# A change to a kernel

A Trainium2 kernel in raw Bass. Each change is traced through the code before it is run; then its result is given, and at the end why.

## The inputs

From the reference program:

~~~python
D_MODEL = 1024
BATCH = 1
SEQ = 256
DEPTH = 2
HEAD_DIM = 64
A_HEADS = D_MODEL // 256
B_HEADS = D_MODEL // 256
C_HEADS = D_MODEL // 128
A_WIDTH = A_HEADS * HEAD_DIM
B_WIDTH = B_HEADS * HEAD_DIM
C_WIDTH = C_HEADS * HEAD_DIM
D_MIX = A_WIDTH + B_WIDTH + C_WIDTH
CHUNK = 128
LN_EPS = 1e-5
RW_DECAY_LORA = 64
RW_A_LORA = 64
RW_GATE_LORA = 128
GN_EPS = 64e-5
C_KV_GROUPS = 2
C_Q_PER_GROUP = C_HEADS // C_KV_GROUPS
C_KV_WIDTH = C_KV_GROUPS * HEAD_DIM
CMP_BLOCK = 32
CMP_STRIDE = 16
CMP_HIDDEN = 2 * HEAD_DIM
SLC_BLOCK = 64
SLC_TOPK = 16
WINDOW = 512
Q_BLOCK = 128
NEG_INF = -1e30
FORCE = 1e4
ROPE_THETA = 500000.0
ROPE_DIM = HEAD_DIM // 4
D_FF = 2816
N_EXPERTS = 8
TOP_K = 2
PLE_DIM = 256
RMS_EPS = 1e-6
N_DENSE = (DEPTH + 1) // 2
N_MOE = DEPTH // 2
A_SIZES = (A_WIDTH, A_WIDTH)
B_SIZES = (B_WIDTH, B_WIDTH, B_WIDTH, RW_DECAY_LORA, RW_A_LORA, RW_GATE_LORA)
C_SIZES = (C_WIDTH,) + (C_KV_WIDTH,) * 6 + (3 * C_HEADS,)
A_COLS = 2 * A_WIDTH
NA_HEADS = 8
def setup_inputs(seed=0):
    out = dict(first_inputs(seed))
    for name, value in second_inputs(seed + 1).items():
        if name != "x":
            out[name + "_2"] = value
    return out
def setup_inputs(seed=0):
    import zlib
    import numpy as np
    out = dict(_drawn_inputs(seed))
    spreads = {}
    factors = {'b_gate_2': 8.0,
     'final_g_2': 7.627,
     'na_rpb_2': 12.928,
     'diff_lambda_2': 5.977,
     'diff_subln_g_2': 4.792,
     'gqa_sink_2': 8.0,
     'router_b': 3.525}
    for name, (base, spread) in spreads.items():
        noise = np.random.default_rng([zlib.crc32(name.encode()), seed]).standard_normal(out[name].shape)
        drawn = base * np.exp(spread * noise) if base else spread * noise
        out[name] = __import__('jax').numpy.asarray(drawn.astype(out[name].dtype))
    for name, factor in factors.items():
        out[name] = (out[name] * factor).astype(out[name].dtype)
    return out
~~~

## The kernel

This version passes the check below. Parts that the changes do not touch are left out, as marked.

~~~python
from contextlib import ExitStack
import math
import numpy as np
import concourse.bass as bass
from concourse import mybir
F32 = mybir.dt.float32
F32R = mybir.dt.float32r
I32 = mybir.dt.int32
ACT = mybir.ActivationFunctionType
ALU = mybir.AluOpType
AX = mybir.AxisListType
P = 128
DM = 1024
SEQ = 256
NBLK = SEQ // P
KT = DM // P
# ... lines 17 to 20 left out
NE = 8
# ... lines 22 to 27 left out
SCALE = HD ** -0.5
# ... lines 29 to 44 left out
        self.sem, self.base, self.step = ctx.enter_context(nc.semaphore(name)), 0, step
    def __call__(self, n):
        return self.sem, (self.base + n) * self.step
    def advance(self, n):
        self.base += n
class Steps:
    def __init__(self, counter, names):
        self.counter, self.base, self.names, self.at = counter, counter.base, list(names), 0
        counter.advance(len(self.names))
    def mark(self, name):
        assert self.names[self.at] == name, (self.names[self.at], name)
        self.at += 1
        return self.counter.sem, 1
    def __call__(self, name):
        return self.counter.sem, self.base + self.names.index(name) + 1
# ... lines 60 to 114 left out
class WeightRing:
# ... lines 116 to 130 left out
    def load(self, sp, n, src=None):
        src = self.plan[n] if src is None else src
        sp.dma_start(self.ring[:, n % SLOTS, 0:src.shape[1]], src).then_inc(self.loaded[n % SLOTS].sem, 16)
    def stream(self, sp, name, used, stop=None):
        first, last = self.range[name]
        until = min(last + SLOTS, len(self.plan))
        if stop is not None:
            until = min(until, first + stop)
        if self.stop_at is not None:
            until = min(until, max(self.stop_at, last))
        while self.next < until:
            n = self.next
            if self.plan[n] is not None:
                if n - SLOTS >= first:
                    sp.wait_ge(*used(n - SLOTS - first))
                self.load(sp, n)
            self.next += 1
class Core:
    def __init__(self, nc, ctx, arg):
# ... lines 150 to 159 left out
        self.psum = ctx.enter_context(nc.psum_tensor("psum", [P, 8 * 512], F32))
        self.bank = [self.psum[:, 512 * i:512 * (i + 1)] for i in range(8)]
        sig = lambda name, step=1: Signal(nc, ctx, name, step)
        self.pe_step, self.act_step, self.dve_step = sig("pe_step"), sig("act_step"), sig("dve_step")
        self.dve_chain, self.act_chain = sig("dve_chain"), sig("act_chain")
        self.pool_step, self.pool_chain = sig("pool_step"), sig("pool_chain")
        self.product, self.act_stored, self.dve_stored = sig("product"), sig("act_stored"), sig("dve_stored")
# ... lines 167 to 169 left out
        self.down_half = sig("down_half")
        self.split_hi, self.split_lo, self.hid_high = sig("split_hi"), sig("split_lo"), sig("hid_high")
        self.h_added, self.norm_summed, self.norm_root = sig("h_added"), sig("norm_summed"), sig("norm_root")
# ... lines 173 to 184 left out
    def sb(self, name, shape, dt=F32):
        return self.ctx.enter_context(self.nc.sbuf_tensor(name, shape, dt))
    def tmp(self, ctx, name, shape, dt=F32):
        self.count += 1
        return ctx.enter_context(self.nc.sbuf_tensor(f"{name}_{self.count}", shape, dt))
    def c(self, name):
        at, rows, width = CONST_AT[name]
# ... lines 192 to 196 left out
def add_square(K, blk, part, n_parts, out):
    width = DM // n_parts
    K.n_sums = n_parts
    return K.nc.scalar.activation(out, K.h[:, blk, part * width:(part + 1) * width], ACT.Square, accum_out=K.sums[:, blk, part:part + 1])
# ... lines 201 to 204 left out
    K.left_square = (blk, part, n_parts)
# ... lines 206 to 217 left out
    at = 0
# ... lines 219 to 250 left out
    nc, arg, W = K.nc, K.arg, K.weights
# ... lines 252 to 292 left out
    def __init__(self, K, ctx, gain_at, cols, banks, parts=None):
        self.K, self.banks, self.parts, self.n_sums = K, banks, parts, K.n_sums
# ... lines 295 to 298 left out
        at = SEQ if self.banks[kt] in self.banks[0:kt] else 0
        return self.K.bank[self.banks[kt]][:, at:at + SEQ]
    def sum(self, v):
        K = self.K
        K.nc.vector.tensor_reduce(self.stat[:, 0, :], K.sums[:, :, 0:self.n_sums], AX.X, ALU.add).then_inc(K.norm_summed.sem, 1)
    def root(self, a):
        K = self.K
# ... lines 306 to 309 left out
        K = self.K
        v.wait_ge(*K.norm_root(1))
        link(v, K.dve_chain, K.nc.vector.reciprocal(self.stat[:, 2, :], self.stat[:, 1, :]))
        for blk in range(NBLK):
# ... lines 314 to 316 left out
        K = self.K
# ... lines 318 to 320 left out
        for blk in range(NBLK):
# ... lines 322 to 327 left out
        K = self.K
# ... lines 329 to 331 left out
        K = self.K
# ... lines 333 to 338 left out
        K = self.K
# ... lines 340 to 342 left out
        for blk in range(NBLK):
# ... lines 344 to 346 left out
        K = self.K
# ... lines 348 to 350 left out
        K = self.K
# ... lines 352 to 366 left out
    def __init__(self, K, ctx, name, used, slots=2, widths=None, tiles=None, places=None):
        self.K, self.used, self.widths, self.tiles = K, used, widths or {}, tiles or {}
# ... lines 369 to 422 left out
def dense_ffn_stage(K, name, weight, factor, gain_at, cols, at_sync=lambda sp: None, leave=False):
    nc, W = K.nc, K.weights
# ... lines 425 to 431 left out
    with ctx:
# ... lines 433 to 468 left out
        with nc.Block() as block:
# ... lines 470 to 483 left out
            def first_up(t):
# ... lines 485 to 488 left out
                def high(k, kt):
                    nc.tensor.matmul(out[k], hi[k][:, kt, :], hn[2][:, kt, :, :], start=(kt == 0), stop=(kt == KT - 1),
                                     skip_group_check=True)
                def low(k, kt):
                    return nc.tensor.matmul(out[k][:, 0:SEQ], lo[k][:, kt, :], hn[0][:, kt, :], start=False, stop=(kt == KT - 1),
                                            skip_group_check=True)
# ... lines 495 to 520 left out
            def tile_up(t, i=None):
                if i is not None or t >= 2:
                    wait(nc.tensor, hid, t - 1, TB, i)
                for k in range(2):
# ... lines 525 to 529 left out
                    for kt in range(KT):
                        nc.tensor.matmul(out, hi[:, kt, :], hn[2][:, kt, :, :], start=(kt == 0), stop=(kt == KT - 1),
                                         skip_group_check=True)
                        last = nc.tensor.matmul(out[:, 0:SEQ], lo[:, kt, :], hn[0][:, kt, :], start=False, stop=(kt == KT - 1),
                                                skip_group_check=True)
                last.then_inc(up.sem, 1)
            def tile_down(t, i=None, opens=False, closes=False):
# ... lines 537 to 542 left out
                for blk in range(NBLK):
                    order = [(j, half) for half in range(2) for j in range(3)] if closes else [(j, half) for j in range(3) for half in range(2)]
                    for j, half in order:
# ... lines 546 to 549 left out
                        if closes and j == 2:
                            last.then_inc(K.down_half.sem, 1)
# ... lines 552 to 582 left out
            def _(act):
# ... lines 584 to 591 left out
                add_square(K, blk, part, n_parts, left_out(n_parts)).then_inc(*act_done.mark("square"))
# ... lines 593 to 615 left out
                for blk in range(NBLK):
                    for half in range(2):
# ... lines 618 to 620 left out
                        act.wait_ge(*K.h_added(2 * blk + half + 1))
                        add_square(K, blk, half, 2, K.bank[4 + 2 * blk + half][:, :])
            @block.vector
            def _(v):
# ... lines 625 to 663 left out
                for blk in range(NBLK):
                    for half in range(2):
                        v.wait_ge(*K.down_half(2 * blk + half + 1))
                        part = K.h[:, blk, half * 512:(half + 1) * 512]
                        nc.vector.scalar_tensor_tensor(part, K.bank[2 * blk + half][:, :], scale[:, blk:blk + 1], part,
                                                       ALU.mult, ALU.add).then_inc(K.h_added.sem, 1)
# ... lines 670 to 681 left out
        at, view = 0, {}
# ... lines 683 to 706 left out
        self.yT = sb("yT", [P, 8, SEQ])
# ... lines 708 to 729 left out
        L = lambda ins: link(v, K.dve_chain, ins)
# ... lines 731 to 734 left out
        for part in (hi, mid, low):
# ... lines 736 to 761 left out
def project_stage(K, T, name, layer):
    nc, W = K.nc, K.weights
# ... lines 764 to 779 left out
    with ctx:
# ... lines 781 to 791 left out
        rhs, U = sb("solve_rhs", [P, 2, HD]), sb("U", [P, 2, 2, HD])
# ... lines 793 to 798 left out
        XX = held[2][:, 0:1024].rearrange("p (h t n) -> p h t n", h=2, t=2)
        NT, NX = rows_in(held[2], 2), rows_in(held[2], 3)
        zb_flat = T.zb.rearrange("p a b -> p (a b)")
        V, B = (zb_flat[:, at:at + 512].rearrange("p (c n) -> p c n", n=P) for at in (1024, 1536))
# ... lines 803 to 826 left out
        bank = K.bank
        rows_of = {"V": (vT, V[:, :, :], 3), "B": (BT, B[:, :, :], 4), "Kd": (KdT, Kd[:, :, :], 4)}
# ... lines 829 to 841 left out
        with nc.Block() as block:
# ... lines 843 to 861 left out
            def _(t):
# ... lines 863 to 867 left out
                def dense(n, half):
# ... lines 869 to 880 left out
                    if half or n == "gates":
                        last.then_inc(K.product.sem, 1)
# ... lines 883 to 959 left out
                def mixed():
# ... lines 961 to 969 left out
                    last.then_inc(K.product.sem, 1)
                def rotate(n):
# ... lines 972 to 977 left out
                    mm(out[:, :], K.c("rotate"), T.qT[:, at:at + 2, :].rearrange("p a b -> p (a b)"),
                       start=True, stop=True).then_inc(K.product.sem, 1)
                def turn_gates():
# ... lines 981 to 984 left out
                    last.then_inc(K.product.sem, 1)
                def compress_part(k):
# ... lines 987 to 998 left out
                    if k == 7:
                        last.then_inc(K.product.sem, 1)
# ... lines 1001 to 1010 left out
                def chunk_solve(c):
# ... lines 1012 to 1015 left out
                    last.then_inc(*pe.mark(("U", c)))
                def chunk_out(c):
                    t.wait_ge(*act(("U", c)))
                    if c < NRC - 1:
                        for tile, par, m in heads(c):
                            mm(s_out(tile, par), mat(Kd, m)[quad(par)], mat(V, m)[quad(par)], start=True, stop=False,
                               skip_group_check=True)
                            last = mm(s_out(tile, par), mat(B, m)[quad(par)], U[quad(par), c % 2, tile, :], start=False, stop=True,
                                      skip_group_check=True)
                        last.then_inc(*pe.mark(("S", c)))
                    for tile, par, m in heads(c):
                        mm(y_out(m, par), mat(RkT, m)[quad(par)], mat(V, m)[quad(par)], start=True, stop=False, skip_group_check=True)
                        if c:
                            mm(y_out(m, par), rT[quad(par), tile, in_chunk(c)], S_[quad(par), c % 2, tile, :],
                               start=False, stop=False, skip_group_check=True)
                        last = mm(y_out(m, par), mat(RbT, m)[quad(par)], U[quad(par), c % 2, tile, :], start=False, stop=True,
                                  skip_group_check=True)
# ... lines 1033 to 1121 left out
            def _(a):
                copy = lambda out, src: nc.scalar.activation(out, src, ACT.Copy)
                def store(n):
                    a.wait_ge(*made(n))
                    src = bank_of(n)
                    if n in zb_tile:
                        ins = copy(T.zb[:, zb_tile[n]:zb_tile[n] + 2, 1:SEQ + 1], two(src))
                    elif n in ("u", "v"):
                        ins = nc.scalar.activation((T.uT if n == "u" else T.v)[:, :, :], two(src), ACT.Gelu_apprx_tanh)
                    elif n == "kv":
                        ins = copy(kcT[:, :, :], two(src))
                    elif n == "keys":
                        ins = copy(T.qT[:, 4:8:2, :], two(src))
                    elif n == "gates":
                        a.wait_ge(*K.moved(8))
                        ins = nc.scalar.activation(gateT, src[0:24, 0:SEQ], ACT.Sigmoid)
                    else:
                        sums = src[:, 0:6 * NCMP].rearrange("p (w n) -> p w n", w=2)
                        link(a, K.act_chain, copy(by_pos[:, :], sums[:, :, 2 * NCMP]))
# ... lines 1141 to 1149 left out
                def copy_rows(n):
                    _, dst, b = rows_of[n]
                    a.wait_ge(*pe(n))
                    copy(dst, bank[b][:, :].rearrange("p (c n) -> p c n", n=P)).then_inc(*act.mark(n))
                def left_parts(i):
                    for h in halves:
                        a.wait_ge(*pe(("NX", i, h)))
                        copy(NX[:, 2 * h:2 * h + 2, :], bank[h][:, 0:SEQ].rearrange("p (c n) -> p c n", n=P)).then_inc(*act.mark(("NX", i, h)))
# ... lines 1158 to 1177 left out
                copy(g_rows, two(bank[2])).then_inc(*act.mark("g"))
# ... lines 1179 to 1193 left out
                copy(NT, bank[0][:, :].rearrange("p (c n) -> p c n", n=P)).then_inc(*act.mark("NT"))
                a.wait_ge(*pe("bonus"))
                copy(bonus[:, :], bank[4][:, 0:2 * NRC]).then_inc(*act.mark("bonus"))
# ... lines 1197 to 1211 left out
                copy(Z[:, :, :], bank[4][:, :].rearrange("p (c n) -> p c n", n=P)).then_inc(*act.mark("Z"))
                for c in chunks:
                    a.wait_ge(*pe(("U", c)))
                    copy(U[:, c % 2, :, :], bank[1][:, 0:P].rearrange("p (t d) -> p t d", d=HD)).then_inc(*act.mark(("U", c)))
# ... lines 1216 to 1238 left out
            def _(v):
# ... lines 1240 to 1255 left out
                def inverse(i, h):
                    v.wait_ge(*pe(("XNX", i, h)))
                    at = 0 if i < last_level else 1
                    old = XX[:, h, at:2, :].rearrange("p x n -> p (x n)")
                    nc.vector.tensor_tensor(old, old, bank[2 + h][:, at * SEQ:512], ALU.subtract).then_inc(*dve.mark(("X", i + 1, h)))
                def store(n):
# ... lines 1262 to 1265 left out
                    elif n == "rows":
                        ins = nc.vector.tensor_copy(T.vrows.rearrange("p w b n -> p b w n"), src[:, :].rearrange("p (b w n) -> p b w n", b=NBLK, w=2))
                    elif n == "gate_rows":
                        ins = nc.vector.tensor_copy(T.gates[:, :, :], two(src, 24))
                    elif n == "mix":
                        ins = mult(T.yT[:, 0:2, :], T.uT[:, :, :], two(src))
                    else:
# ... lines 1273 to 1276 left out
                        old = T.qT[:, at:at + 2, :]
                        new = T.qr[:, at:at + 2, :] if at < 4 else old
                        mult(rotated, two(src), over(T.sin))
                        L(mult(new, old, over(T.cos)))
# ... lines 1281 to 1422 left out
    K.product.advance(len(jobs))
# ... lines 1424 to 1430 left out
    for kt in range(4):
# ... lines 1432 to 1439 left out
def nsa_stage(K, T, layer, leave):
    nc, W = K.nc, K.weights
    name = f"w_out{layer}"
    first, _ = W.range[name]
    U, LEAD, NP, NPT = 6 * 4, 2, 3, 6
# ... lines 1445 to 1452 stand in the diff
    half = lambda t, j: t[j * HD:(j + 1) * HD]
    rows_of = lambda blk: slice(blk * P, (blk + 1) * P)
    Y = T.zb.rearrange("p a b -> p (a b)")[:, 1536:2048].rearrange("p (c n) -> p c n", n=P)
    ctx = ExitStack()
    with ctx:
        sb = lambda nm, shape: K.tmp(ctx, nm, shape)
        kcmp, vcmp = sb("kcmp", [P, 2, NCMP]), sb("vcmp", [NCMP, 2, HD])
        logit, prob, probT = sb("logit", [P, 2, 2, SEQ]), sb("prob", [P, NP, 2, SEQ]), sb("probT", [P, NPT, 4, P])
        negmax, total, coef = (sb(n, [P, U, 2]) for n in ("negmax", "total", "coef"))
# ... lines 1462 to 1470 stand in the diff
                return half(kcmp, j)[:, g, :]
            return half(T.qT, j)[:, 4 + 2 * kind_of(u) + (j != g), 0:nk]
        def query_of(u, j):
            return half(T.qT if kind_of(u) == COMPRESSED else T.qr, j)[:, pair_of(u), rows_of(blk_of(u))]
        def bias_of(u):
            nk = keys_of(u)
            if kind_of(u) == COMPRESSED:
                return K.c("cmp_mask")[:, blk_of(u) * 16:blk_of(u) * 16 + NCMP].unsqueeze(1).broadcast_to([P, 2, NCMP])
            return K.c("later_key")[:, SEQ - nk:].unsqueeze(1).broadcast_to([P, 2, nk])
        def value_of(u, kb):
            g = pair_of(u) // 2
            if kind_of(u) == COMPRESSED:
                return vcmp[:, g, :]
            return T.vrows[:, kind_of(u), kb, g * HD:(g + 1) * HD]
        def gate_of(u):
            at = 6 * pair_of(u) + (1, 2, 0)[kind_of(u)]
            return T.gates[:, blk_of(u), at:at + 4:3]
        def turned_at(u, j, kb, buf):
# ... lines 1489 to 1512 stand in the diff
                    if u:
                        t.wait_ge(*st(u))
                    else:
                        t.wait_ge(*act("vcmp"))
                    for j in range(2):
                        for kb in range(blocks_of(u)):
                            last = nc.tensor.transpose(turned_at(u, j, kb, turned_bank),
                                                       prob[:, u % NP, j, kb * P:min((kb + 1) * P, keys_of(u))], K.c("ident"))
                    last.then_inc(tu.sem, 1)
                def values(g):
                    members = range(3 * g, 3 * g + 3)
                    t.wait_ge(*st(members[-1] + 1))
                    if g:
# ... lines 1526 to 1552 stand in the diff
                        for par in PARITIES:
                            c, tile = divmod(m, 2)
                            last = mm(value_bank[quad(par), tile * SEQ + c * RC:tile * SEQ + (c + 1) * RC],
                                      Y.rearrange("p c n -> p (c n)")[quad(par), m * HD:(m + 1) * HD],
# ... lines 1557 to 1562 stand in the diff
                    last = mm(turned_bank[0:NCMP, P + g * HD:P + (g + 1) * HD], hid[:, 1, g * NCMP:(g + 1) * NCMP], T.cmp_w2[:, 1, :],
# ... lines 1564 to 1581 stand in the diff
                L = lambda ins: link(v, K.dve_chain, ins)
                def logits(u):
                    nk = keys_of(u)
                    v.wait_ge(*sc(u + 1))
# ... lines 1586 to 1592 stand in the diff
                    L(nc.vector.reciprocal(coef[:, u, :], total[:, u, :]))
                    L(nc.vector.tensor_tensor(coef[:, u, :], coef[:, u, :], gate_of(u), ALU.mult))
                    seen = K.c("cmp_seen")[:, blk_of(u) * 16:blk_of(u) * 16 + NCMP]
                    for j in range(2):
                        p, c = prob[:, u % NP, j, 0:keys_of(u)], coef[:, u, j:j + 1]
                        if kind_of(u) == COMPRESSED:
                            ins = nc.vector.scalar_tensor_tensor(p, p, c, seen, ALU.mult, ALU.mult)
# ... lines 1600 to 1608 stand in the diff
                        L(nc.vector.tensor_tensor(Y, Y, T.y_scale[:, :, :], ALU.mult))
                        L(nc.vector.reciprocal(stat[:, 0, :], stat[:, 2, :]))
                        L(nc.vector.tensor_tensor(all_m(Y), all_m(Y), stat[:, 0, :].unsqueeze(2).broadcast_to([P, 2 * NRC, HD]), ALU.mult))
                        nc.vector.tensor_tensor(Y, Y, T.y_shift[:, :, :], ALU.add).then_inc(*dve.mark("y"))
                    if s == 2:
                        v.wait_ge(*pe("y_turned"))
# ... lines 1615 to 1625 stand in the diff
                def exps(u):
                    nk = keys_of(u)
                    a.wait_ge(*lg(u + 1))
                    if u >= NP:
                        a.wait_ge(*tu(u - NP + 1))
                    for j in range(2):
                        ins = nc.scalar.activation(prob[:, u % NP, j, 0:nk], logit[:, u % 2, j, 0:nk], ACT.Exp,
                                                   bias=negmax[:, u, j:j + 1], accum_out=total[:, u, j:j + 1])
                    ins.then_inc(ex.sem, 1)
                def store_turned(u):
                    a.wait_ge(*tu(u + 1))
                    if u >= NPT:
                        a.wait_ge(*pv(group_of(u - NPT) + 1))
                    rows, kb = min(P, keys_of(u)), blocks_of(u)
                    src = turned_bank[0:rows, :].rearrange("p (j k q) -> p j k q", j=2, k=2)[:, :, 0:kb, :]
                    dst = probT[0:rows, u % NPT, :, :].rearrange("p (j k) q -> p j k q", j=2)[:, :, 0:kb, :]
# ... lines 1642 to 1648 stand in the diff
                copy(vcmp[:, :, :], turned_bank[0:NCMP, P:2 * P].rearrange("p (g d) -> p g d", g=2)).then_inc(*act.mark("vcmp"))
                for s in range(1, U + LEAD + 2):
                    if s < U:
                        exps(s)
                    if 0 <= s - LEAD < U:
                        store_turned(s - LEAD)
                    u = s - LEAD - 1
                    if 0 <= u < U and u % 3 == 2:
                        store_values(group_of(u))
                load_sqrt(K)
                for blk in range(NBLK):
                    for part in range(2):
# ... lines 1661 to 1675 stand in the diff
        self.slab = [sig(f"expert_slab{s}", 16) for s in range(SLOTS)]
        self.placed, self.weighed, self.gathered = sig("placed"), sig("weighed"), sig("gathered")
        self.x_high, self.x_low = sig("x_high"), sig("x_low")
        self.high = [sig(f"expert_high{k}") for k in range(3)]
        self.low = [sig(f"expert_low{k}") for k in range(3)]
        self.used = [sig(f"expert_used{k}") for k in range(3)]
        self.silu, self.hid, self.turned = sig("moe_silu"), sig("moe_hidden"), sig("moe_turned")
        self.hid_high, self.hid_low = sig("moe_hid_high"), sig("moe_hid_low")
        self.y_out, self.scattered, self.added = sig("y_out"), sig("scattered"), sig("added")
        self.back_turned, self.back_out = sig("back_turned"), sig("back_out")
MAX_ITEMS = NE + 3
def moe_stage(K, T, layer):
    nc, arg = K.nc, K.arg
    ctx = ExitStack()
    with ctx:
        rows = K.tmp(ctx, "hn_rows", [P, NBLK, DM])
        def first_loads(sp):
            for c in range(3):
                for k, w in enumerate(("moe_w1", "moe_w3", "moe_w2")):
# ... lines 1695 to 1708 left out
def moe_route(K, T, layer, rows, slot_of, gate_of, table, place, backT, gather, first_loads):
    nc, M = K.nc, K.moe
    ctx = ExitStack()
    with ctx:
# ... lines 1713 to 1716 left out
        lg, first, second, chosen = sb("logits", be), sb("first", be), sb("second", be), sb("chosen", [P, 1 + NBLK, NE])
# ... lines 1718 to 1722 left out
        pe = Steps(K.pe_step, [("turned", b) for b in range(4)] + ["logits", "places"])
        act = Steps(K.act_step, ["root", ("copied", 0), ("copied", 2), "exp"])
        dve = Steps(K.dve_step, ["sums", "router", ("copied", 1), ("copied", 3), "rows", "gap", "chosen"])
# ... lines 1726 to 1730 left out
        with nc.Block() as block:
# ... lines 1732 to 1771 left out
            def _(v):
# ... lines 1773 to 1791 left out
                for blk in range(NBLK):
                    L(nc.vector.scalar_tensor_tensor(lg[:, blk, :], by_expert[:, blk * NE:(blk + 1) * NE], stat[:, 0, blk:blk + 1],
                                                     T.router_b[:, :], ALU.mult, ALU.add))
                for n, hot in ((0, first), (1, second)):
                    L(nc.vector.tensor_reduce(m[:, n, :], lg[:, :, :], AX.X, ALU.max))
                    tt(hot[:, :, :], lg[:, :, :], wide(m[:, n, :]), ALU.is_equal)
# ... lines 1798 to 1800 left out
                    if n == 0:
                        L(nc.vector.scalar_tensor_tensor(lg[:, :, :], hot[:, :, :], -3e38, lg[:, :, :], ALU.mult, ALU.add))
# ... lines 1803 to 1841 left out
def moe_experts(K, slot_of, gate_of, table, place, backT, gather):
    nc, arg, W, M = K.nc, K.arg, K.weights, K.moe
# ... lines 1844 to 1850 left out
    with ctx:
# ... lines 1852 to 1861 left out
        part = lambda n, k, half: w_parts[n][:, k, half * HALF:(half + 1) * HALF]
        BACK, ADD_BANKS = K.bank[7], (5, 6, 7, 5)
        with nc.Block() as block:
# ... lines 1865 to 1892 left out
            def _(t):
# ... lines 1894 to 1897 left out
                def up(c, k, i):
                    out = K.bank[2 + c % 2][:, :]
                    for half in range(2):
                        t.wait_ge(low[k].sem, i * 2 * CH + (2 * (CH + c) + half + 1))
                        hi, lo = (part(n, k, half).rearrange("p (a b) -> p a b", b=512) for n in range(2))
                        for j in range(2):
                            kt = 4 * k + 2 * half + j
                            for m, (x, w) in enumerate(((0, hi), (0, lo), (1, hi))):
# ... lines 1906 to 1913 left out
                def down(c, i):
# ... lines 1915 to 1917 left out
                    for j in range(2):
                        t.wait_ge(low[W2].sem, i * 2 * CH + (2 * (CH + c) + j + 1))
                        for m, (x, w) in enumerate(((0, 0), (0, 1), (1, 0))):
                            for n in range(2):
                                last = nc.tensor.matmul(K.bank[n][:, :], hid_parts[x][:, j * P:(j + 1) * P],
                                                        part(w, W2, j)[:, n * 512:(n + 1) * 512], start=(c == 0 and j == 0 and m == 0),
                                                        stop=(c == LAST and j == 1 and m == 2), skip_group_check=True)
                        last.then_inc(used[W2].sem, 1)
                def scatter(i):
                    t.wait_ge(M.y_out.sem, i + 1)
                    t.wait_ge(M.back_out.sem, i + 1)
                    for n in range(4):
                        blk, half = divmod(n, 2)
                        if n == 3:
                            t.wait_ge(M.added.sem, i * 4 + 1)
# ... lines 1933 to 1935 left out
                with t.Fori(0, items) as i:
                    t.wait_ge(M.x_high.sem, i * 2 + 2)
                    t.wait_ge(M.x_low.sem, i * 2 + 2)
                    for c in range(CH):
# ... lines 1940 to 1947 left out
                        if c == 6:
                            t.wait_ge(M.weighed.sem, i + 1)
                            t.wait_ge(M.added.sem, i * 4 + 4)
# ... lines 1951 to 1959 left out
            def _(a):
# ... lines 1961 to 1973 left out
                with a.Fori(0, items) as i:
# ... lines 1975 to 1980 left out
                    nc.scalar.activation(y[:, :], K.psum[:, 0:DM], ACT.Copy).then_inc(M.y_out.sem, 1)
# ... lines 1982 to 2004 left out
                nc.scalar.activation(y[:, :], K.psum[:, 0:DM], ACT.Copy).then_inc(M.y_out.sem, 1)
                load_sqrt(K)
                for n in range(4):
                    a.wait_ge(M.added.sem, items * 4 + (n + 1))
                    add_square(K, n // 2, n % 2, 2, K.bank[n][:, :])
            @block.vector
            def _(v):
# ... lines 2012 to 2034 left out
                def add(i):
                    for n in range(4):
# ... lines 2037 to 2039 left out
                        nc.vector.tensor_tensor(to, to, K.bank[ADD_BANKS[n]][:, :], ALU.add).then_inc(M.added.sem, 1)
# ... lines 2041 to 2071 left out
def ple_stage(K, T, layer, name, at_sync=lambda sp: None):
    nc, W = K.nc, K.weights
# ... lines 2074 to 2079 left out
    with ctx:
# ... lines 2081 to 2086 left out
        pe = Steps(K.pe_step, [("proj", 0), ("proj", 1), ("gate", 0), ("gate", 1), ("proj", 2), ("proj", 3)]
                   + [("gate", i) for i in range(2, count)])
        act = Steps(K.act_step, [("gate", i) for i in every])
        dve = Steps(K.dve_step, [("mixed", i) for i in every])
        rows = lambda b: slice(b * SEQ, (b + 1) * SEQ)
        over = lambda blocks: slice(blocks[0] * SEQ, (blocks[-1] + 1) * SEQ)
        with nc.Block() as block:
            @block.sync
            def _(sp):
                at_sync(sp)
                W.stream(sp, name, lambda n: S.split(n) if n < n_slabs else pe(("proj", n_slabs - 1)))
# ... lines 2098 to 2136 left out
            def _(a):
# ... lines 2138 to 2146 left out
                def squares(i):
                    n, blocks, bank = parts[i]
                    a.wait_ge(*K.h_added(i + 1))
                    for b in blocks:
                        add_square(K, b, n, n_slabs, K.bank[bank][:, rows(b)])
# ... lines 2152 to 2161 left out
            def _(v):
# ... lines 2163 to 2168 left out
                for i, (n, blocks, bank) in enumerate(parts):
# ... lines 2170 to 2176 left out
                    nc.vector.tensor_tensor(part, part, mixed.rearrange("p (b c) -> p b c", c=SEQ), ALU.add).then_inc(K.h_added.sem, 1)
    norm.done()
    S.done()
    K.h_added.advance(count)
# ... lines 2181 to 2210 left out
MIXER_JOBS = [(kind, 0, n) for n, kind in enumerate(PROJECT_KINDS)]
# ... lines 2212 to 2216 left out
JOB_AT = {job: i for i, job in enumerate(MIXER_JOBS)}
# ... lines 2218 to 2223 left out
def mixer_stage(K, T, name, layer):
    nc, W = K.nc, K.weights
    first, _ = W.range[name]
    jobs, n_jobs, n_pieces = MIXER_JOBS, len(MIXER_JOBS), len(PIECE_OWNER)
    sc, lg, ex, nm_, tu, st, pv, ou = K.att
# ... lines 2229 to 2233 left out
    NP, NPT, NS = 2, 2, 8
    NA, DIFF, WINDOW = range(3)
    blocks = range(NBLK)
    at = lambda blk: slice(blk * P, (blk + 1) * P)
    half_of = lambda t, j: t[j * HD:(j + 1) * HD]
    kind_of = lambda u: u // 8
    blk_of = lambda u: u % 8 // 4
    pair_of = lambda u: u % 4
    ctx = ExitStack()
    with ctx:
# ... lines 2244 to 2253 left out
        yb, diff_sq = T.v[:, :, 0:512], T.v[:, :, 512:1024]
# ... lines 2255 to 2261 left out
        turned_bank, value_bank = K.bank[6], K.bank[7]
        score_banks = K.psum[:, 4 * 512:6 * 512].rearrange("p (j n) -> p j n", n=512)[:, :, 0:SEQ]
# ... lines 2264 to 2292 left out
        def bias_of(u):
            kind, blk, p = kind_of(u), blk_of(u), pair_of(u)
            if kind == NA:
                return T.bias8[:, 2 * p:2 * p + 2, (2 - 2 * blk) * 64:(6 - 2 * blk) * 64]
            if kind == DIFF:
                return T.bias4[:, p, (1 - blk) * P:(3 - blk) * P].unsqueeze(1).broadcast_to([P, 2, SEQ])
            return T.bias8[:, 2 * p:2 * p + 2, (1 - blk) * P:(3 - blk) * P]
        def rows_of(u, j, kb):
            kind, p = kind_of(u), pair_of(u)
            if kind == NA:
                return T.v[:, kb, (2 * p + j) * HD:(2 * p + j + 1) * HD]
            if kind == DIFF:
                return T.v[:, kb, 512 + p * P:512 + (p + 1) * P]
            return T.v[:, kb, 1024 + (p // 2) * HD:1024 + (p // 2 + 1) * HD]
# ... lines 2307 to 2310 left out
        with nc.Block() as block:
            @block.sync
            def _(sp):
# ... lines 2314 to 2321 left out
                sp.wait_ge(*lg(8))
# ... lines 2323 to 2325 left out
            def _(t):
# ... lines 2327 to 2337 left out
                def out_product(i, half):
# ... lines 2339 to 2343 left out
                    for blk in blocks:
                        for part in range(2):
# ... lines 2346 to 2350 left out
                            if kt == KT - 1:
                                last.then_inc(K.down_half.sem, 1)
                    if half and n < 3:
                        last.then_inc(K.product.sem, 1)
                def dense(i, half):
# ... lines 2356 to 2362 left out
                    if half == 0 and kind == "branch" and n == 0:
                        t.wait_ge(*(ou(8) if b == NA else dve("diff_low") if b == DIFF else dve("window_low")))
# ... lines 2365 to 2385 left out
                    if half:
                        last.then_inc(K.product.sem, 1)
                def scores(u):
                    if u % 8 == 0:
                        for i in ((2, 3), (8, 9), (13, 14))[kind_of(u)]:
                            t.wait_ge(*stored(i))
                    if u == 16:
                        t.wait_ge(*K.moved(2))
                    if u:
                        t.wait_ge(*lg(u))
                    for j in range(2):
                        q, k = score_of(u, j)
                        last = mm(score_banks[:, j, :], q, k, start=True, stop=True)
                    last.then_inc(sc.sem, 1)
# ... lines 2400 to 2408 left out
                def values(u):
# ... lines 2410 to 2413 left out
                    if u:
                        t.wait_ge(*ou(u))
# ... lines 2416 to 2439 left out
                for s in range(N_UNITS + 1):
# ... lines 2441 to 2450 left out
                    if s == 18:
                        t.wait_ge(*ou(s - 1))
# ... lines 2453 to 2472 left out
            def _(a):
                copy = lambda out, src: nc.scalar.activation(out, src, ACT.Copy)
                def split(i):
                    for q in pieces_by(i):
# ... lines 2477 to 2479 left out
                        if q >= PIECE_SLOTS:
                            a.wait_ge(*K.product(PIECE_OWNER[q - PIECE_SLOTS] + 1))
                        copy(high_piece(q), raw_piece(q)).then_inc(K.split_hi.sem, 1)
                def store(i):
# ... lines 2484 to 2486 left out
                    a.wait_ge(*K.product(i + 1))
                    if kind != "gate":
                        copy_out(i, copy).then_inc(K.act_stored.sem, 1)
# ... lines 2490 to 2498 left out
                def exps(u):
                    a.wait_ge(*lg(u + 1))
# ... lines 2501 to 2508 left out
                def store_turned(u):
# ... lines 2510 to 2513 left out
                    copy(probT[:, u % NPT, 0:n, :], turned_bank[:, 0:n * P].rearrange("p (n q) -> p n q", q=P)).then_inc(st.sem, 1)
                def store_values(u):
                    a.wait_ge(*pv(u + 1))
                    if kind_of(u) == DIFF:
                        copy(yb[:, blk_of(u), at(pair_of(u))], value_bank[:, 0:P]).then_inc(ou.sem, 1)
                    elif kind_of(u) == WINDOW:
                        copy(yc[:, pair_of(u), at(blk_of(u))], value_bank[:, 0:P]).then_inc(ou.sem, 1)
                    else:
                        copy(T.y_parts[0][:, pair_of(u), at(blk_of(u))], value_bank[:, 0:P]).then_inc(K.value_high.sem, 1)
                norm.root(a)
                a.wait_ge(*W.arrived(first))
                for k in range(4):
                    copy(sub(high_piece(k // 2), k), sub(raw_piece(k // 2), k)).then_inc(K.split_hi.sem, 1)
# ... lines 2527 to 2558 left out
                a.wait_ge(*K.product(JOB_AT["branch", 1, 3] + 1))
                a.wait_ge(*ou(N_UNITS))
                copy(T.y_parts[0], yc).then_inc(*act.mark("window_high"))
                for i in range(FIRST_STEP_JOB + N_UNITS + 1, n_jobs):
                    store(i - 1)
                    if i in merged_after:
                        c = merged_after[i]
                        a.wait_ge(*K.product(last_gate + 1))
                        a.wait_ge(*stored(JOB_AT["branch", 2, c]))
                        copy(merged(hn[0], c), merged(T.mergedT, c)).then_inc(*act.mark(("merged_high", c)))
                    split(i)
                load_sqrt(K)
                for blk in blocks:
                    for part in range(2):
# ... lines 2573 to 2575 left out
                        a.wait_ge(*K.h_added(2 * blk + part + 1))
                        add_square(K, blk, part, 2, K.bank[2 * blk + part][:, :])
            @block.vector
            def _(v):
# ... lines 2580 to 2585 left out
                def store(i):
# ... lines 2587 to 2589 left out
                    v.wait_ge(*K.product(i + 1))
# ... lines 2591 to 2602 left out
                def logits(u):
# ... lines 2604 to 2616 left out
                    ins.then_inc(lg.sem, 1)
# ... lines 2618 to 2632 left out
                def value_low(u):
# ... lines 2634 to 2637 left out
                    nc.vector.tensor_tensor(lo, value_bank[:, 0:P], as_f(hi), ALU.subtract).then_inc(ou.sem, 1)
                def diff_squares(u):
                    v.wait_ge(*ou(u))
                    nc.vector.tensor_tensor(diff_sq, yb, yb, ALU.mult).then_inc(*dve.mark("squares"))
# ... lines 2642 to 2707 left out
                v.wait_ge(*K.product(JOB_AT["branch", 1, 3] + 1))
# ... lines 2709 to 2718 left out
                for blk in blocks:
                    for part in range(2):
                        v.wait_ge(*K.down_half(2 * blk + part + 1))
                        old = K.h[:, blk, part * 512:(part + 1) * 512]
                        nc.vector.scalar_tensor_tensor(old, K.bank[4 + 2 * blk + part][:, :], 0.5, old,
                                                       ALU.mult, ALU.add).then_inc(K.h_added.sem, 1)
# ... lines 2725 to 2742 left out
def row_norm_stage(K, g, again, out=None):
# ... lines 2744 to 2819 left out
        K = Core(nc, ctx, arg)
# ... lines 2821 to 2828 left out
    K.const1 = K.tmp(tensors, "shape_consts1", [P, CONST_W - KEPT_W])
    T = Block1Tensors(K, tensors)
# ... lines 2831 to 2903 left out
        at, rows, width = CONST_AT[name]
# ... lines 2905 to 2918 left out
~~~

## The check

Each version is built for the chip and then run in the instruction-level simulator with its race detector on. The run must end, and the outputs must be finite and agree with the reference within bounds. A version can fail by a data race, a semaphore race, a deadlock, NaN or inf, wrong values, a read of memory that it has not written, or a refusal by the build. The simulator fills memory that was never written with NaN and refuses most reads of bytes that still belong to an earlier tile. The race detector takes semaphore waits and drains, with what follows from them, as order. Queue order serves between TensorE's matmuls and transposes, except in the row-tile case below; on another engine it does not order a compute instruction's write after an earlier compute instruction's read, whatever the distance. It also counts as data races, when nothing orders them, two engines on one PSUM bank and 32-partition quadrant, reads included; two matmuls from different row tiles of one tiling mode into one bank and quadrant; and two Pool instructions in which different Q7 cores both read or both write the same 16 partitions, the cores being counted from each operand's start partition. A wait on an engine's compute instruction covers its earlier compute instructions. Most reads of SBUF or PSUM bytes last written under another tensor's name are refused, padding included.

## Change 1, to the kernel above

~~~diff
--- before.py
+++ after.py
@@ -1445,8 +1445,8 @@
     SELECTED, WINDOWED, COMPRESSED = range(3)
     sc, lg, ex, nm_, tu, st, pv, ou = K.att
     kind_of = lambda u: u % 3
-    blk_of = lambda u: u // 3 % 2
-    pair_of = lambda u: u // 6
+    blk_of = lambda u: u // 12
+    pair_of = lambda u: u // 3 % 4
     group_of = lambda u: u // 3
     keys_of = lambda u: NCMP if kind_of(u) == COMPRESSED else (blk_of(u) + 1) * P
     blocks_of = lambda u: -(-keys_of(u) // P)
@@ -1462,9 +1462,11 @@
         hid = T.cmp_hidden
         pe = Steps(K.pe_step, ["compressed", "y_turned"])
         act = Steps(K.act_step, ["kcmp", "vcmp"])
-        dve = Steps(K.dve_step, ["y", "yb"])
+        dve = Steps(K.dve_step, ["y", "yb"] + [("added", r) for r in range(3)])
         turned_bank, value_bank = K.bank[6], K.bank[7]
-        score_banks = K.psum[:, 4 * 512:6 * 512].rearrange("p (j n) -> p j n", n=512)
+        def score_banks(u):
+            at = 2 + 2 * (u % 2)
+            return K.psum[:, at * 512:(at + 2) * 512].rearrange("p (j n) -> p j n", n=512)
         def key_of(u, j):
             g, nk = pair_of(u) // 2, keys_of(u)
             if kind_of(u) == COMPRESSED:
@@ -1489,24 +1491,24 @@
             rows = min(P, keys_of(u) - kb * P)
             col = 2 * j + kb
             return buf[0:rows, col * P:(col + 1) * P] if buf is not probT else probT[0:rows, u % NPT, col, :]
-        N_OUT = 4 * KT
-        def out_until(s):
-            return min(3 + s, 8 if s < 4 else 16 if s < 9 else 20 if s < 15 else 24 if s < 21 else 28)
+        N_ROUND, N_OUT = 8, 4 * KT
+        OUT_UNTIL = [0, 2, 3, 4, 6, 7, 8, 8, 10, 11, 13, 14, 16, 16, 18, 19, 21, 22, 24, 24, 26, 27, 28, 29, 30, 30, 30]
+        ADD_AT = {7: 0, 13: 1, 19: 2}
         with nc.Block() as block:
             @block.sync
             def _(sp):
                 W.stream(sp, f"compress{layer}", lambda n: K.product(0))
-                W.stream(sp, name, lambda n: K.product(n + 1) if n < 3 else K.down_half(2 * NBLK))
+                W.stream(sp, name, lambda n: K.down_half(4 if n < 2 else 8))
             @block.tensor
             def _(t):
                 mm = nc.tensor.matmul
                 def scores(u):
-                    if u:
-                        t.wait_ge(*lg(u))
+                    if u >= 2:
+                        t.wait_ge(*lg(u - 1))
                     if u == COMPRESSED:
                         t.wait_ge(*act("kcmp"))
                     for j in range(2):
-                        last = mm(score_banks[:, j, 0:keys_of(u)], query_of(u, j), key_of(u, j), start=True, stop=True)
+                        last = mm(score_banks(u)[:, j, 0:keys_of(u)], query_of(u, j), key_of(u, j), start=True, stop=True)
                     last.then_inc(sc.sem, 1)
                 def turn(u):
                     t.wait_ge(*nm_(u + 1))
@@ -1526,27 +1528,28 @@
                         t.wait_ge(*ou(g))
                     else:
                         t.wait_ge(*dve("yb"))
-                    for j in range(2):
-                        terms = [(u, kb) for u in members for kb in range(blocks_of(u))]
-                        for n, (u, kb) in enumerate(terms):
+                    terms = [(u, kb) for u in members for kb in range(blocks_of(u))]
+                    for n, (u, kb) in enumerate(terms):
+                        for j in range(2):
                             last = mm(value_bank[j * HD:(j + 1) * HD, 0:P], value_of(u, kb), turned_at(u, j, kb, probT),
-                                      start=(n == 0), stop=(n == len(terms) - 1))
+                                      start=(n == 0), stop=(n == len(terms) - 1), skip_group_check=True)
                     last.then_inc(pv.sem, 1)
                 def out_product(n):
-                    kt, blk, part = n // 4, n % 4 // 2, n % 2
-                    if n % 8 == 0:
+                    rnd, k, part = n // N_ROUND, n % N_ROUND // 2, n % 2
+                    blk, kt = rnd % 2, 4 * (rnd // 2) + k
+                    if n % N_ROUND == 0 and rnd:
+                        t.wait_ge(*dve(("added", rnd - 1)))
+                    if part == 0 and kt % 2 == 0 and blk == 0:
                         t.wait_ge(*W.arrived(first + kt // 2))
-                    if n == 8:
+                    if n == 4:
                         t.wait_ge(*dve("yb"))
-                    if n >= 16 and n % 4 == 0:
-                        t.wait_ge(*ou(2 * (kt - 4) + 2))
+                    if kt >= 4 and part == 0:
+                        t.wait_ge(*ou(4 * blk + kt - 4 + 1))
                     w = W.slab(first + kt // 2, DM)
-                    last = mm(K.bank[2 * blk + part][:, :], T.yT[:, kt, rows_of(blk)], w[:, kt % 2, part * 512:(part + 1) * 512],
-                              start=(kt == 0), stop=(kt == KT - 1))
-                    if kt == KT - 1:
+                    last = mm(K.bank[part][:, :], T.yT[:, kt, rows_of(blk)], w[:, kt % 2, part * 512:(part + 1) * 512],
+                              start=(k == 0), stop=(k == 3), skip_group_check=True)
+                    if k == 3:
                         last.then_inc(K.down_half.sem, 1)
-                    elif n % 8 == 7:
-                        last.then_inc(K.product.sem, 1)
                 def turn_y():
                     t.wait_ge(*dve("y"))
                     for m in range(2 * NRC):
@@ -1557,6 +1560,7 @@
                                       K.c("ident")[quad(par), quad(par)], start=True, stop=True)
                     last.then_inc(*pe.mark("y_turned"))
                 scores(0)
+                scores(1)
                 for side in range(2):
                     mm(turned_bank[side * HD:(side + 1) * HD, 0:2 * NCMP], T.cmp_w2[:, 0, :], hid[:, 0, :], start=True, stop=True)
                 for g in range(2):
@@ -1564,18 +1568,18 @@
                               start=True, stop=True)
                 last.then_inc(*pe.mark("compressed"))
                 for s in range(1, U + LEAD + 1):
-                    if s < U:
-                        scores(s)
+                    if s + 1 < U:
+                        scores(s + 1)
                     if 0 <= s - LEAD < U:
                         turn(s - LEAD)
-                    for n in range(out_until(s - 1) if s > 1 else 0, out_until(s)):
+                    for n in range(OUT_UNTIL[s - 1], OUT_UNTIL[s]):
                         out_product(n)
                     if s == 1:
                         turn_y()
                     u = s - LEAD - 1
                     if u >= 0 and u % 3 == 2:
                         values(group_of(u))
-                for n in range(N_OUT - 4, N_OUT):
+                for n in range(OUT_UNTIL[-1], N_OUT):
                     out_product(n)
             @block.vector
             def _(v):
@@ -1586,7 +1590,7 @@
                     if u >= 2:
                         v.wait_ge(*ex(u - 1))
                     out = logit[:, u % 2, :, 0:nk]
-                    L(nc.vector.scalar_tensor_tensor(out, score_banks[:, :, 0:nk], SCALE, bias_of(u), ALU.mult, ALU.add))
+                    L(nc.vector.scalar_tensor_tensor(out, score_banks(u)[:, :, 0:nk], SCALE, bias_of(u), ALU.mult, ALU.add))
                     nc.vector.tensor_reduce(negmax[:, u, :], out, AX.X, ALU.max, negate=True).then_inc(lg.sem, 1)
                 def normalize(u):
                     v.wait_ge(*ex(u + 1))
@@ -1600,9 +1604,16 @@
                         else:
                             ins = nc.vector.tensor_scalar(p, p, c, None, ALU.mult)
                     ins.then_inc(nm_.sem, 1)
+                def add_round(r, part):
+                    v.wait_ge(*K.down_half(2 * r + part + 1))
+                    old = K.h[:, r % 2, part * 512:(part + 1) * 512]
+                    return nc.vector.tensor_tensor(old, K.bank[part][:, :], old, ALU.add)
                 for s in range(U + 1):
                     if s < U:
                         logits(s)
+                    if s in ADD_AT:
+                        add_round(ADD_AT[s], 0)
+                        add_round(ADD_AT[s], 1).then_inc(*dve.mark(("added", ADD_AT[s])))
                     if s == 0:
                         stat = T.gn_stat
                         all_m = lambda t: t.rearrange("p c (t d) -> p (c t) d", d=HD)
@@ -1615,11 +1626,8 @@
                         nc.vector.tensor_copy(T.yT[:, 2:4, :], value_bank[:, :].rearrange("p (a b) -> p a b", b=SEQ)).then_inc(*dve.mark("yb"))
                     if s >= 1:
                         normalize(s - 1)
-                for blk in range(NBLK):
-                    for part in range(2):
-                        v.wait_ge(*K.down_half(2 * blk + part + 1))
-                        old = K.h[:, blk, part * 512:(part + 1) * 512]
-                        nc.vector.tensor_tensor(old, K.bank[2 * blk + part][:, :], old, ALU.add).then_inc(K.h_added.sem, 1)
+                for part in range(2):
+                    add_round(3, part).then_inc(K.h_added.sem, 1)
             @block.scalar
             def _(a):
                 copy = lambda out, src: nc.scalar.activation(out, src, ACT.Copy)
@@ -1642,7 +1650,7 @@
                     copy(dst, src).then_inc(st.sem, 1)
                 def store_values(g):
                     a.wait_ge(*pv(g + 1))
-                    copy(T.yT[:, 4 + g // 2, rows_of(g % 2)], value_bank[:, 0:P]).then_inc(ou.sem, 1)
+                    copy(T.yT[:, 4 + g % 4, rows_of(g // 4)], value_bank[:, 0:P]).then_inc(ou.sem, 1)
                 exps(0)
                 a.wait_ge(*pe("compressed"))
                 copy(kcmp[:, :, :], turned_bank[:, 0:2 * NCMP].rearrange("p (g n) -> p g n", g=2)).then_inc(*act.mark("kcmp"))
@@ -1661,15 +1669,14 @@
                         if leave and 2 * blk + part == 3:
                             leave_square(K, blk, part, 2)
                             continue
-                        a.wait_ge(*K.h_added(2 * blk + part + 1))
-                        add_square(K, blk, part, 2, K.bank[4 + 2 * blk + part][:, :])
+                        a.wait_ge(*(K.h_added(part + 1) if blk else dve(("added", 2))))
+                        add_square(K, blk, part, 2, K.bank[2 + 2 * blk + part][:, :])
     for s in (sc, lg, ex, nm_, tu, st):
         s.advance(U)
     pv.advance(U // 3)
     ou.advance(U // 3)
-    K.product.advance(3)
-    K.down_half.advance(2 * NBLK)
-    K.h_added.advance(2 * NBLK)
+    K.down_half.advance(8)
+    K.h_added.advance(2)
 class MoeSignals:
     def __init__(self, nc, ctx):
         sig = lambda name, step=1: Signal(nc, ctx, name, step)
~~~

### Trace

1. The diff, hunk by hunk.
   - `blk_of`, `pair_of`: unit order changes from pair-major to block-major.
   - `dve` Steps gains three `("added", r)` names; `score_banks(u)` takes banks 2,3 for even u and banks 4,5 for odd u.
   - `OUT_UNTIL`, `N_ROUND`, `ADD_AT` replace `out_until`; the weight stream waits on `K.down_half(4)` or `(8)`.
   - `scores` waits `lg(u - 1)` from u = 2.
   - `values` interleaves j; `out_product` works in four rounds on banks 0,1.
   - `scores(1)` is issued early and `scores(s + 1)` in the loop; the `OUT_UNTIL` ranges are used, with a tail after the loop.
   - DVE: `logits` reads the new bank pair; `add_round` runs at s = 7, 13, 19 and at the end.
   - ACT: `store_values` gets a new destination; the squares go to banks 2..5 with new waits.
   - Advances: `product` none, `down_half` 8, `h_added` 2.

2. Unit maps. U = 24. For u = 0..11 `u // 12` is 0 and for 12..23 it is 1; `u // 3 % 4` gives pairs 0..3 in each block. `group_of(u) = u // 3` gives g = 0..7, so block is g // 4 and pair is g % 4. `store_values` writes `T.yT[:, 4 + g % 4, rows_of(g // 4)]`, which matches. The maps agree.

3. Score banks. Does `scores(2)` overwrite bank 2 while `logits(0)` reads it? It waits `lg(1)`, raised by the `tensor_reduce` that follows the PSUM read of unit 0 on DVE, and a wait covers earlier DVE work. `scores(23)` waits `lg(22)`, the end of `logits(21)`, the previous user of banks 4,5. `scores(2)` also waits `act("kcmp")`, since COMPRESSED is 2; ACT reaches that mark after `exps(0)`, which needs only `lg(1)`, and PE has marked `compressed` before its loop. This closes.

4. Rounds. n = 0..7: rnd 0, block 0, kt 0..3. n = 8..15: block 1, kt 0..3. n = 16..23: block 0, kt 4..7. n = 24..31: block 1, kt 4..7. Each round raises `down_half` twice at k = 3. `add_round(r, part)` waits `2r + part + 1` and adds into `K.h[:, r % 2, ...]`, which is the right block. Can round 1 overwrite bank 0 before the add of round 0 has read it? n = 8 waits `dve(("added", 0))`, raised by the part 1 add, and that covers the part 0 add too. Each bank gets `start` at k = 0 and `stop` at k = 3; the Trainium skill's PSUM page puts the bit clearing within one bank's written quadrants, so banks 0 and 1 do not disturb each other.

5. Interleaving j in `values`. Output partitions 0..63 and 64..127 of bank 7 are disjoint quadrants. By that same page's zero-region rule, the first matmul of j = 1 clears only quadrants 2 and 3, leaving j = 0's sums alone. Both use the same row extent, so this is a change of column tile and not of row tile. It holds.

6. Weights. Slabs 0,1 (kt 0..3) are last read in round 1, and `down_half(4)` is its end. Slabs 2,3 are last read in round 3, and `down_half(8)` is its end. Arrivals are waited for at block 0, even kt, part 0: n = 0, 4, 16, 20. If slab 3 must wait for slot 0, that needs only round 1, before any use of slab 3. The removed `product` increments match the removed advance.

7. `OUT_UNTIL` by index: 0:0, 1:2, 2:3, 3:4, 4:6, 5:7, 6:8, 7:8, 8:10, 9:11, 10:13, 11:14, 12:16, 13:16, 14:18, 15:19, 16:21, 17:22, 18:24, 19:24, 20:26, 21:27, 22:28, 23:29, 24:30, 25:30, 26:30. That is 27 entries for s = 1..26, with n = 30, 31 in the tail. First trips: s = 1 issues n = 0, 1. n = 4 comes at s = 4 and waits `yb`, marked at DVE s = 2 after `y_turned` from PE s = 1. That is satisfiable.

8. DVE rounds against PE. DVE s = 7 waits `down_half(2)`: n = 7 is issued at PE s = 6, which needs `turn(4)` and so `nm_(5)` from DVE s = 5. DVE s = 13 waits for n = 15, issued at PE s = 12; DVE s = 19 waits for n = 23, issued at PE s = 18, whose `turn(16)` needs DVE s = 17. The returns `added` 0, 1, 2 are needed by n = 8 (s = 8), n = 16 (s = 14), n = 24 (s = 20). No cycle there.

9. Do the attention outputs exist when the later rounds ask for them? The line is `if kt >= 4 and part == 0: t.wait_ge(*ou(4 * blk + kt - 4 + 1))`. On PE, `values(g)` is issued when `s - LEAD - 1 = 3g + 2`, so s = 3g + 5: 5, 8, 11, 14, 17, 20, 23, 26 for g = 0..7. Round 2:
   - n = 16 (s = 14) needs `ou(1)`, g = 0 at s = 5.
   - n = 18 (s = 15) needs `ou(2)`, s = 8.
   - n = 20 (s = 16) needs `ou(3)`, s = 11.
   - n = 22 (s = 18) needs `ou(4)`, g = 3 at s = 14.
   
   All of these lie behind in the queue.

10. Round 3. n = 24 at s = 20 needs `ou(5)`, g = 4 at s = 17. n = 26 at s = 21 needs `ou(6)`, g = 5 at s = 20. For n = 28, `OUT_UNTIL[22] = 28` and `OUT_UNTIL[23] = 29`, so it is issued at s = 23. There rnd = 3, k = 28 % 8 // 2 = 2, kt = 4 + 2 = 6, blk = 1, part = 0, and the wait is `ou(4 + 2 + 1) = ou(7)`.
    The seventh `ou` increment comes from `store_values(6)`, behind `a.wait_ge(*pv(g + 1))`, that is `pv(7)`. The seventh `pv` increment is on `values(6)`, issued at s = 23. Within that trip the order is `scores(s + 1)`, `turn(s - LEAD)`, the `out_product` loop, and only then `values(group_of(u))`. So PE waits for `ou(7)` ahead of the instructions that lead to it.

11. Could anything else raise `ou` or `pv` here? `ou` is raised by `store_values` alone and `pv` by `values` alone. Both are used once per group, and the final `advance(U // 3)` of 8 confirms one per group. The PE stream waits in program order; the LDWEIGHTS pull-ahead in the Trainium skill's TensorE page does not move matmuls past one another. The cycle stands: PE at `ou(7)`, ACT at `pv(7)`, `values(6)` behind PE's wait. In the old schedule kt = 6 waited `ou(6)` at s = 21, after `values(5)` at s = 20, so it had no such cycle.

12. The rest. ACT squares for block 0 wait `("added", 2)`, the final add of block 0, and block 1 waits the two `h_added`. Banks 2..5 were last read by `logits(22)` and `logits(23)`, which `exps` has already waited for. `leave_square` details are left out. None of this would be reached.

13. Ranking. No race or bad value shows before trip 23, where the PE wait depends on later PE work under every timing. The forecast is a hang in the second attention-fed round, at out product 28.

Verdict before the run: it deadlocks (chance of passing: 3 in 100).

### Result

The version deadlocked.

~~~text
DeadlockException: Deadlock detected!
simulate(): machine quiescent with 12 timeline(s) still parked — deadlock:
  Core 0: DVE waits for PE, PE waits for DVE.
  The program has branches, so an instruction said to be still to come may never run.
  Core 0: DVE is stuck at I-2477 (TensorTensor, kernel.py:1610): down_half (Sem125) is 6 and must be >= 7. PE I-2165 (Matmult, kernel.py:1549) would add 1, but comes 32 instructions after I-2128, where PE is stuck; 37 more instructions would add to it.
  Core 0: PE is stuck at I-2128 (Matmult, kernel.py:1549): att_valued_stored (Sem144) is 6 and must be >= 7. DVE I-14170 (TensorTensor, kernel.py:2645) would add 1, but comes 1114 instructions after I-2477, where DVE is stuck; 57 more instructions would add to it.
  Core 0: PL is stuck at I-2680 (EventSemaphore): barrier_Pool_Activation_PE_DVE_SP_gather (Sem96) is 0 and must be >= 4. DVE I-2675 (Drain, just before kernel.py:334) would add 1, but comes 3 instructions after I-2477, where DVE is stuck; 63 more instructions would add to it.
  Core 0: ACT is stuck at I-2651 (Activation, kernel.py:1633): att_valued (Sem143) is 6 and must be >= 7. PE I-2140 (Matmult
~~~

## Trying a fix

Step 10 found it. PE at I-2128 is out product 28, holding `att_valued_stored` at 6 where `ou(7)` needs 7; ACT's stall at `att_valued` 6 is `pv(7)`. DVE's `down_half` wait for 7 is `add_round(3, 0)`, merely downstream. `OUT_UNTIL[23]` must stay at 28.

~~~diff
--- before.py
+++ after.py
@@ -1493,5 +1493,5 @@
             return buf[0:rows, col * P:(col + 1) * P] if buf is not probT else probT[0:rows, u % NPT, col, :]
         N_ROUND, N_OUT = 8, 4 * KT
-        OUT_UNTIL = [0, 2, 3, 4, 6, 7, 8, 8, 10, 11, 13, 14, 16, 16, 18, 19, 21, 22, 24, 24, 26, 27, 28, 29, 30, 30, 30]
+        OUT_UNTIL = [0, 2, 3, 4, 6, 7, 8, 8, 10, 11, 13, 14, 16, 16, 18, 19, 21, 22, 24, 24, 26, 27, 28, 28, 30, 30, 30]
         ADD_AT = {7: 0, 13: 1, 19: 2}
         with nc.Block() as block:
~~~

Products 28 and 29 now both come at s = 24, after `values(6)` at s = 23; ACT reaches `store_values(6)` with only `turn(21)` and `exps(23)` ahead, both already fed. Products 30 and 31 stay in the tail behind `values(7)` at s = 26. The list keeps 27 entries and 32 products. The remaining risk is a fault hidden after the hang, in the final squares or in left-out users of the changed counters. Chance of passing: 88 in 100.

The patched version passed the check.

The run confirms that one table entry was enough; the patched version was not run on a chip. The patch cures the fault: no wait is added or dropped, and all that is given up is product 28's place in trip 23, beside `turn(21)`. The forecast's "only `turn(21)` and `exps(23)` ahead" is short: `store_turned(21)` also stands before `store_values(6)`, and `values(6)` itself waits for `st(21)` and `ou(6)`.

## Why change 1 failed

The deciding order is in the printed code, and a wait cannot be met by work queued behind it on the same engine. Before the change the cap in `out_until` left the kt 7 products to the tail, and each kt 6 product came after the group it asked for. The Trainium skill's TensorE page has matmuls stay in program order, so a chip would hang too (not run).

The trace in hindsight. The verdict was right. Step 10 decided it, with step 11 excluding another source within the stage. Step 11 has one false remark on the old schedule: "kt = 6 waited `ou(6)` at s = 21". The old `out_until(20)` is 23, `out_until(21)` is 24 and `out_until(22)` is 25, so product 24, the first with kt = 6, came at s = 22. Its conclusion holds, since `values(5)` is at s = 20. Step 6 stayed conditional on the left-out slot count. The patched version settles the doubts of steps 3 to 8 and 12 for the checker, since it keeps those lines but for the one entry `OUT_UNTIL[23]`; the failing run stopped before the final adds and before the squares of both blocks.

To carry over. Work that alone leads to the increment a wait needs, directly or through another engine, must stand ahead of that wait if both are in one engine's queue. In a software-pipelined loop, compute the trip of the wait and of that work: a later trip for the work is a deadlock, and where the trips are equal, check which of the two the loop body issues first.
